# A change to a kernel

A Trainium2 kernel in Tile. Each change is traced through the code before it is run; then its result is given, and at the end why.

## The inputs

From the reference program:

~~~python
D_MODEL = 1024
BATCH = 1
SEQ = 512
DEPTH = 2
N_MIXERS = 2
EPS = 1e-6
LRU_WIDTH = 1280
LRU_BLOCKS = 10
LRU_BLOCK_W = LRU_WIDTH // LRU_BLOCKS
LRU_CONV = 4
LRU_C = 8.0
N_HEADS = 16
HEAD_DIM = 64
N_KV = 4
GROUP = N_HEADS // N_KV
N_BRANCH = 3
CMP_BLOCK = 32
CMP_STRIDE = 16
CMP_HIDDEN = 256
SEL_BLOCK = 64
N_SELECT = 8
WINDOW = 512
Q_BLOCK = 64
FORCED_BONUS = 1e4
NEG = -1e30
Q_COLS = N_HEADS * HEAD_DIM
KV_COLS = 2 * N_KV * HEAD_DIM
NSA_IN = Q_COLS + N_BRANCH * KV_COLS + N_BRANCH * N_HEADS
D_FF = 3072
FFN_CONV = 3
kernel_name = "hybrid_rglru_nsa_convffn"
_drawn_inputs = setup_inputs
def setup_inputs(seed: int = 0) -> dict:
    key = jax.random.key(seed)
    ks = iter(jax.random.split(key, 32))
    n_a = len(range(0, DEPTH, N_MIXERS))
    n_b = len(range(1, DEPTH, N_MIXERS))
    def nrm(shape, scale):
        return jax.random.normal(next(ks), shape, jnp.float32) * scale
    def gain(shape):
        return 1.0 + nrm(shape, 0.05)
    x = nrm((BATCH, SEQ, D_MODEL), 1.0)
    lru_norm_g = gain((n_a, D_MODEL))
    lru_w_in = nrm((n_a, D_MODEL, 2 * LRU_WIDTH), D_MODEL ** -0.5)
    lru_conv_w = nrm((n_a, LRU_CONV, LRU_WIDTH), LRU_CONV ** -0.5)
    lru_conv_b = nrm((n_a, LRU_WIDTH), 0.02)
    lru_gate_w = nrm((n_a, 2, LRU_BLOCKS, LRU_BLOCK_W, LRU_BLOCK_W), LRU_BLOCK_W ** -0.5)
    lru_gate_b = nrm((n_a, 2, LRU_WIDTH), 0.1)
    a_c = jax.random.uniform(next(ks), (n_a, LRU_WIDTH), jnp.float32, 0.9, 0.999)
    s = a_c ** (1.0 / LRU_C)
    lru_a_param = jnp.log(s) - jnp.log1p(-s)
    lru_w_out = nrm((n_a, LRU_WIDTH, D_MODEL), LRU_WIDTH ** -0.5)
    nsa_norm_g = gain((n_b, D_MODEL))
    nsa_w_in = nrm((n_b, D_MODEL, NSA_IN), D_MODEL ** -0.5)
    nsa_cmp_pos = nrm((n_b, 2, CMP_BLOCK, HEAD_DIM), 0.1)
    nsa_cmp_w1 = nrm((n_b, 2, CMP_BLOCK * HEAD_DIM, CMP_HIDDEN), (CMP_BLOCK * HEAD_DIM) ** -0.5)
    nsa_cmp_b1 = nrm((n_b, 2, CMP_HIDDEN), 0.02)
    nsa_cmp_w2 = nrm((n_b, 2, CMP_HIDDEN, HEAD_DIM), CMP_HIDDEN ** -0.5)
    nsa_w_out = nrm((n_b, Q_COLS, D_MODEL), Q_COLS ** -0.5)
    ffn_norm_g = gain((DEPTH, D_MODEL))
    ffn_w_in = nrm((DEPTH, D_MODEL, 2 * D_FF), D_MODEL ** -0.5)
    ffn_conv_w = nrm((DEPTH, FFN_CONV, D_FF), FFN_CONV ** -0.5)
    ffn_conv_b = nrm((DEPTH, D_FF), 0.02)
    ffn_w_out = nrm((DEPTH, D_FF, D_MODEL), D_FF ** -0.5)
    final_norm_g = gain((D_MODEL,))
    return {"x": x, "lru_norm_g": lru_norm_g, "lru_w_in": lru_w_in, "lru_conv_w": lru_conv_w,
            "lru_conv_b": lru_conv_b, "lru_gate_w": lru_gate_w, "lru_gate_b": lru_gate_b,
            "lru_a_param": lru_a_param, "lru_w_out": lru_w_out, "nsa_norm_g": nsa_norm_g,
            "nsa_w_in": nsa_w_in, "nsa_cmp_pos": nsa_cmp_pos, "nsa_cmp_w1": nsa_cmp_w1,
            "nsa_cmp_b1": nsa_cmp_b1, "nsa_cmp_w2": nsa_cmp_w2, "nsa_w_out": nsa_w_out,
            "ffn_norm_g": ffn_norm_g, "ffn_w_in": ffn_w_in, "ffn_conv_w": ffn_conv_w,
            "ffn_conv_b": ffn_conv_b, "ffn_w_out": ffn_w_out, "final_norm_g": final_norm_g}
def setup_inputs(seed=0):
    import zlib
    import numpy as np
    out = dict(_drawn_inputs(seed))
    spreads = {}
    factors = {'lru_gate_b': 3.014, 'nsa_norm_g': 2.73, 'nsa_cmp_b1': 8.0, 'ffn_conv_b': 3.863}
    for name, (base, spread) in spreads.items():
        noise = np.random.default_rng([zlib.crc32(name.encode()), seed]).standard_normal(out[name].shape)
        drawn = base * np.exp(spread * noise) if base else spread * noise
        out[name] = __import__('jax').numpy.asarray(drawn.astype(out[name].dtype))
    for name, factor in factors.items():
        out[name] = (out[name] * factor).astype(out[name].dtype)
    return out
~~~

## The kernel

This version passes the check below. Parts that the changes do not touch are left out, as marked.

~~~python
from contextlib import ExitStack
import numpy as np
import concourse.bass as bass
import concourse.bacc as bacc
import concourse.tile as tile
from concourse import mybir
from concourse.bass_utils import run_bass_kernel_spmd
F32 = mybir.dt.float32
F32R = mybir.dt.float32r
AF = mybir.ActivationFunctionType
ALU = mybir.AluOpType
AX = mybir.AxisListType
NEG = -1e30
NT = 512
KD = 8
NB = 10
NF = 24
DMA = 3
NP = 10
ORD = (3, 0, 2, 1)
BASE = 10
HP = 100
KA, DEF = 8, 5
FILL = ((-.1, .2), (.2, .5), (.66, .8), (.8, 1.), (1., 1.18), (1.18, 1.36), (1.36, 1.54), (1.68, 1.8),
        (1.8, 2.), (2., 2.25), (2.66, 2.8)) + ((2.3, 2.45), (2.45, 2.6)) + tuple(
            (2.8 + .19 * m, 2.99 + .19 * m) for m in range(6))
SLOPE = [2.0 ** (-0.5 * (h + 1)) for h in range(16)]
P_LRUG, P_NSAG, P_FFNG, P_FING = 0, 8, 16, 32
P_CW, P_CB, P_GB, P_AP = 40, 80, 90, 110
P_FW, P_FB = 120, 264
P_B1, P_POS = 312, 316
P_END = 380
C_ID, C_D, C_DC, C_SC, C_ROW, C_ONE, C_SL = 0, 128, 640, 768, 776, 777, 778
C_END = 794
def constants():
    c = np.zeros((128, C_END), np.float32)
    p = np.arange(128)[:, None]
    c[:, C_ID:C_ID + 128] = np.eye(128)
    d = np.arange(512)[None] - 384 - p
    c[:, C_D:C_D + 512] = np.where(d <= 0, d, NEG)
    for i in range(4):
        t = 128 * i + p
        j = np.arange(32)[None]
        dd = np.where((16 * j + 31 <= t) & (j < 31), 16 * j + 15.5 - t, NEG)
        c[:, C_DC + 32 * i:C_DC + 32 * i + 32] = dd
# ... lines 46 to 48 left out
    c[:, C_ROW] = np.arange(128) >= 31
    c[:, C_ONE] = 1.0
    c[:, C_SL:C_SL + 16] = SLOPE
    return c
class Trunk:
    def __init__(self, ctx, tc, a, stages):
        self.ctx, self.tc, self.a, self.stages = ctx, tc, a, stages
        self.nc = tc.nc
        nc = self.nc
        self.T, self.V, self.S, self.G = nc.tensor, nc.vector, nc.scalar, nc.gpsimd
        ep = lambda **k: ctx.enter_context(tc.tile_pool(**k))
        self.cp = ep(name="cp", bufs=1)
        self.wp = ep(name="wp", bufs=2)
        self.np_ = ep(name="np", bufs=2)
    def plan(self):
        a, w = self.a, []
        nsa = (0, 0)
        if "lru" in self.stages:
            gw = lambda n: (a["lru_gate"][n], 256, True)
            for n in range(NB):
                w.append((a["lru_in"][n], 1024, True))
                w.append((a["lru_in"][NB + n], 1024, True))
                if n > 0:
                    w.append(gw(n - 1))
            oa = [(a["lru_oa"][m], 128 * KA, True) for m in range(KD)]
            ob = [(a["lru_ob"][m], 128 * (NB - KA), True) for m in range(KD)]
            w += [gw(NB - 1)] + oa[:DEF] + ob[:DEF]
            for m in range(DEF, KD):
                w += [oa[m], ob[m]]
        for l in range(2):
            if l == 1 and "nsa" in self.stages:
                n0 = len(w)
                w += self.nsa_plan()
                nsa = (n0, len(w) + DMA)
            if f"ffn{l}" in self.stages:
                for f in range(NF):
                    w.append((a["ffn_in"][l, f], 1024, True))
                    w.append((a["ffn_in"][l, NF + f], 1024, True))
                for m in range(KD):
                    for c in range(3):
                        w.append((a["ffn_out"][l, m, c], 1024, True))
        self.ws, self.wi, self.wd, self.wsp = w, 0, 0, 0
        self.wraw, self.wt = {}, {}
        self.wx_in = lambda i: not nsa[0] <= i < nsa[1]
        self.spl = 2
    def wtile(self, i, dt, name):
        if i % 3 == 2 and self.wx_in(i):
            return self.wx.tile([128, 1024], dt, name=name + "x")
        return self.wp.tile([128, 1024], dt, name=name)
    def _dma(self, i):
        src, n, sp = self.ws[i]
        raw = self.wtile(i, F32, "wraw")
        self.nc.sync.dma_start(raw[:, :n], src)
        self.wraw[i] = raw
    def _split(self, i):
        src, n, sp = self.ws[i]
        raw = self.wraw.pop(i)
        hi = self.wtile(i, F32R, "whi")
        lo = self.wtile(i, F32R, "wlo")
        self.S.activation(hi[:, :n], raw[:, :n], AF.Copy)
        self.V.tensor_sub(lo[:, :n], raw[:, :n], hi[:, :n].bitcast(F32))
        self.wt[i] = (hi, lo)
    def w(self):
        i = self.wi
        self.wi += 1
        while self.wd < min(i + DMA, len(self.ws)):
            self._dma(self.wd)
            self.wd += 1
        while self.wsp < min(i + 1 + self.spl, len(self.ws)):
            with self.tc.high_priority(offset=HP):
                self._split(self.wsp)
            self.wsp += 1
        return self.wt.pop(i)
    def mm3(self, ps, wh, wl, xh, xl, first, last):
        mm = self.T.matmul
        mm(ps, wh, xh, start=first, stop=False)
        mm(ps, wh, xl, start=False, stop=False)
        mm(ps, wl, xh, start=False, stop=last)
    def proj(self, ps, w, xs, ks, nk=KD, M=128, off=0):
        hi, lo = w
        for j, k in enumerate(ks):
            xh, xl = xs[k]
            sl = slice(j * M, (j + 1) * M)
            self.mm3(ps, hi[:, sl], lo[:, sl], xh, xl, k == 0, k == nk - 1)
    def tact(self, out, in_, func, **k):
        ins = self.S.activation(out, in_, func, **k)
        ins = getattr(ins, "ins", ins)
        grp = {AF.Tanh: AF.Sigmoid}.get(func, func)
        if grp == self.tgrp:
            deps = [] if self.manual else self.tins[:1]
        else:
            deps, self.tins, self.tgrp = self.tins, [], grp
        for d in deps:
            self.tc.add_manual_dep(ins, d, mybir.DependencyInfo(
                mybir.DependencyClass.NoSync, mybir.DependencyReason.DATA), reason="table order")
        self.tins.append(ins.name)
    def norm_begin(self, gcol):
        self.gcol = gcol
        self.ssum = self.np_.tile([128, NT], F32, name="ssum", bufs=1)
        self.xs = [None] * KD
    def norm_add(self, k, split=True):
        if split:
            self.norm_split(k)
        self.norm_sq(k)
    def norm_split(self, k):
        x = self.x[k]
        g = self.prm[:, self.gcol + k:self.gcol + k + 1]
        xh = self.cp.tile([128, NT], F32R, name=f"xh{k}")
        xl = self.cp.tile([128, NT], F32R, name=f"xl{k}")
        self.S.activation(xh, x, AF.Copy, scale=g)
        self.V.scalar_tensor_tensor(xl, x, g, xh.bitcast(F32), op0=ALU.mult, op1=ALU.subtract)
        self.xs[k] = (xh, xl)
    def norm_sq(self, k):
        x = self.x[k]
        if k == 0:
            self.S.activation(self.ssum, x, AF.Square)
        else:
            sq = self.np_.tile([128, NT], F32, name="sq")
            self.S.activation(sq, x, AF.Square)
            self.V.tensor_add(self.ssum, self.ssum, sq)
    def norm_finish(self, newps):
        T, V = self.T, self.V
        for k in self.sqpend:
            self.norm_sq(k)
        self.sqpend = []
        ps = newps()
        for t in range(4):
            T.matmul(ps[:, t:t + 1], self.ssum[:, 128 * t:128 * t + 128],
                     self.cst[:, C_ONE:C_ONE + 1], start=True, stop=True)
        v = self.np_.tile([128, 4], F32, name="nv", bufs=1)
        V.tensor_scalar(v, ps[:, :4], 1.0 / 1024.0, 1e-6, op0=ALU.mult, op1=ALU.add)
        self.rtok = self.np_.tile([128, 4], F32, name="rtok", bufs=1)
        self.G.tensor_tensor(self.rtok, v, self.mhalf, op=ALU.pow)
    def norm_spread(self, newps):
        T = self.T
        ps = newps()
        for t in range(4):
            T.matmul(ps[:, 128 * t:128 * t + 128], self.rtok[:, t:t + 1].to_broadcast([128, 128]),
                     self.ident, start=True, stop=True)
        self.rbc = self.np_.tile([128, NT], F32, name="rbc", bufs=1)
        self.S.activation(self.rbc, ps, AF.Copy)
    def start(self):
        nc, a = self.nc, self.a
        self.prm = self.cp.tile([128, P_END], F32, name="prm")
        self.cst = self.cp.tile([128, C_END], F32, name="cst")
        self.x = [self.cp.tile([128, NT], F32, name=f"x{k}") for k in range(KD)]
        self.plan()
        self.tins, self.tgrp, self.manual = [], None, False
        self.mhalf = self.cp.tile([128, 4], F32, name="mhalf")
        self.V.memset(self.mhalf, -0.5)
        warm = self.cp.tile([128, 4], F32, name="warm")
        self.S.activation(warm, self.mhalf, AF.Copy)
        nc.scalar.dma_start(self.prm, a["prm"])
        for k in range(KD):
            nc.sync.dma_start(self.x[k], a["x"][k])
            if k in (0, 3):
                self._dma(self.wd)
                self.wd += 1
        nc.scalar.dma_start(self.cst, a["cst"])
        self.ident = self.cst[:, C_ID:C_ID + 128]
    def run(self):
        wx = ExitStack()
        extra = lambda: wx.enter_context(self.tc.tile_pool(name="wx", bufs=1))
        self.wx = extra()
        self.start()
        st = self.stages
        g0 = {"lru": P_LRUG, "ffn0": P_FFNG, "nsa": P_NSAG, "ffn1": P_FFNG + 8}
        seq = [s for s in ("lru", "ffn0", "nsa", "ffn1") if s in st]
        self.norm_begin(g0[seq[0]])
        self.sqpend = list(range(KD))
        for k in range(KD):
            self.norm_split(k)
            if k in (0, 4):
                self._split(self.wsp)
                self.wsp += 1
        for s, nx in zip(seq, seq[1:] + [None]):
            self.next_g = g0[nx] if nx else P_FING
            self.next_split = nx is not None
            if s == "lru":
                self.lru()
            elif s == "nsa":
                wx.close()
                self.spl = 1
                self.nsa()
                self.wx = extra()
                self.spl = 2
            else:
                self.ffn(int(s[-1]))
        if self.next_split or seq[-1][:3] != "ffn":
            with self.tc.tile_pool(name="fin_ps", bufs=2, space=bass.MemoryType.PSUM) as fp:
                for _ in self.final(slice(0, NT), lambda: fp.tile([128, NT], F32, name="acc")):
                    pass
        wx.close()
    def resid(self, m, ps, last=True):
        self.V.tensor_add(self.x[m], ps, self.x[m])
        if last:
            if m == 0:
                self.norm_begin(self.next_g)
            self.norm_add(m, self.next_split)
    def final(self, ts, newps, sq=None):
        T, V, prm = self.T, self.V, self.prm
        n = (ts.stop - ts.start) // 128
        parts = [self.ssum[:, ts]] + ([sq] if sq is not None else [])
        ps = newps()
        for t in range(n):
            for j, p in enumerate(parts):
                T.matmul(ps[:, t:t + 1], p[:, 128 * t:128 * t + 128], self.cst[:, C_ONE:C_ONE + 1],
                         start=(j == 0), stop=(j == len(parts) - 1))
        v = self.np_.tile([128, 4], F32, name="fv")
        V.tensor_scalar(v[:, :n], ps[:, :n], 1.0 / 1024.0, 1e-6, op0=ALU.mult, op1=ALU.add)
        rt = self.np_.tile([128, 4], F32, name="frt")
        self.G.tensor_tensor(rt[:, :n], v[:, :n], self.mhalf[:, :n], op=ALU.pow)
        yield
        ps = newps()
        for t in range(n):
            T.matmul(ps[:, 128 * t:128 * t + 128], rt[:, t:t + 1].to_broadcast([128, 128]),
                     self.ident, start=True, stop=True)
        for k in range(KD):
            x = self.x[k][:, ts]
            if "raw" not in self.stages:
                V.scalar_tensor_tensor(x, x, prm[:, P_FING + k:P_FING + k + 1], ps[:, :128 * n],
                                       op0=ALU.mult, op1=ALU.mult)
            (self.nc.scalar if k % 2 else self.nc.sync).dma_start(self.a["out"][k][:, ts], x)
    def lru(self):
        S, V, G, T, prm = self.S, self.V, self.G, self.T, self.prm
        with ExitStack() as s:
            hp = s.enter_context(self.tc.tile_pool(name="lru_h", bufs=1))
            p = s.enter_context(self.tc.tile_pool(name="lru_t", bufs=2))
            acc = s.enter_context(self.tc.tile_pool(name="lru_ps", bufs=6, space=bass.MemoryType.PSUM))
            col = lambda c: prm[:, c:c + 1]
            newacc = lambda: acc.tile([128, NT], F32, name="acc")
            py, px, pg = {}, {}, {}
            y, xc, xcs, r, ig, u, sq = {}, {}, {}, {}, {}, {}, {}
            hy = {}
            def project(d, n):
                d[n] = acc.tile([128, NT], F32, name="acc")
                self.proj(d[n], self.w(), self.xs, range(KD))
            def yev(n):
                y[n] = hp.tile([128, NT], F32R, name=f"hh{n}").bitcast(F32)
                V.tensor_mul(y[n], py[n], self.rbc)
            def conv(n):
                xr = p.tile([128, NT], F32, name="xr")
                V.tensor_mul(xr, px[n], self.rbc)
                xc[n] = p.tile([128, NT], F32, name="xc", bufs=3)
                S.activation(xc[n], xr, AF.Identity, scale=col(P_CW + 30 + n), bias=col(P_CB + n))
                for k in (2, 1, 0):
                    d = 3 - k
                    V.scalar_tensor_tensor(xc[n][:, d:], xr[:, :NT - d], col(P_CW + 10 * k + n),
                                           xc[n][:, d:], op0=ALU.mult, op1=ALU.add)
                ch = p.tile([128, NT], F32R, name="ch")
                cl = p.tile([128, NT], F32R, name="cl")
                S.activation(ch, xc[n], AF.Copy)
                V.tensor_sub(cl, xc[n], ch.bitcast(F32))
                xcs[n] = (ch, cl)
            def gate_mm(n):
                hi, lo = self.w()
                pg[n] = []
                for j in range(2):
                    ps = acc.tile([128, NT], F32, name="pg", bufs=2)
                    sl = slice(128 * j, 128 * j + 128)
                    self.mm3(ps, hi[:, sl], lo[:, sl], *xcs[n], True, True)
                    pg[n].append(ps)
            def gate_act(n):
                r[n] = hp.tile([128, NT], F32R, name=f"hl{n}").bitcast(F32)
                ig[n] = p.tile([128, NT], F32, name="ig", bufs=6)
                self.tact(r[n], pg[n][0], AF.Sigmoid, bias=col(P_GB + n))
                self.tact(ig[n], pg[n][1], AF.Sigmoid, bias=col(P_GB + 10 + n))
                u[n] = p.tile([128, NT], F32, name="u", bufs=6)
                self.tact(u[n], r[n], AF.Tanh, scale=self.sp[:, 0, n:n + 1])
                G.tensor_mul(ig[n], ig[n], xc[n])
            def exps(ns):
                for n in ns:
                    self.tact(r[n], r[n], AF.Exp, scale=self.sp[:, 1, n:n + 1])
            def sqrts(ns):
                for n in ns:
                    sq[n] = p.tile([128, NT], F32, name="sqr", bufs=5)
                    self.tact(sq[n], u[n], AF.Sqrt)
            def gelus(ns):
                for n in ns:
                    self.tact(y[n], y[n], AF.Gelu_apprx_tanh)
            def back1(n):
                V.scalar_tensor_tensor(u[n], r[n], 1.0, u[n], op0=ALU.add, op1=ALU.mult)
                S.activation(r[n], u[n], AF.Copy, scale=-1.0, bias=1.0)
                V.tensor_mul(ig[n], ig[n], sq[n])
            def back2(n):
                V.scalar_tensor_tensor(ig[n], r[n], 1.0, ig[n], op0=ALU.add, op1=ALU.mult)
                V.tensor_tensor_scan(u[n], r[n], ig[n], 0.0, op0=ALU.mult, op1=ALU.add)
                G.tensor_mul(u[n], u[n], y[n])
            def back3(n):
                hh = hp.tile([128, NT], F32R, name=f"hh{n}")
                hl = hp.tile([128, NT], F32R, name=f"hl{n}")
                S.activation(hh, u[n], AF.Copy)
                V.tensor_sub(hl, u[n], hh.bitcast(F32))
                hy[n] = (hh, hl)
            groups = [[n, n + 1] for n in range(0, NB, 2)]
            late = []
            def at(d, *fs):
                while len(late) <= d:
                    late.append([])
                late[d] += fs
            def tick():
                if late:
                    for f in late.pop(0):
                        f()
            def burst(ns):
                at(0, lambda: exps(ns))
                at(1, lambda: sqrts(ns))
                at(2, lambda: gelus(ns))
                for j, n in enumerate(ns):
                    at(2 + j, lambda n=n: back1(n))
                    at(3 + j, lambda n=n: back2(n))
                    at(4 + j, lambda n=n: back3(n))
            last = {g[-1]: g for g in groups}
            for n in range(NB):
                project(py, n)
                if n > 0:
                    conv(n - 1)
                if n > 1:
                    gate_act(n - 2)
                    if n - 2 in last:
                        burst(last[n - 2])
                tick()
                project(px, n)
                if n > 0:
                    gate_mm(n - 1)
                if n == 0:
                    self.norm_finish(newacc)
                    self.norm_spread(newacc)
                    self.sp = self.softplus(hp)
                yev(n)
                tick()
            def outp(ps, ks):
                hi, lo = self.w()
                for j, k in enumerate(ks):
                    sl = slice(j * 128, j * 128 + 128)
                    self.mm3(ps, hi[:, sl], lo[:, sl], *hy[k], k == 0, k == NB - 1)
            conv(NB - 1)
            gate_act(NB - 2)
            if NB - 2 in last:
                burst(last[NB - 2])
# ... lines 389 to 396 left out
            for m in range(DEF):
                po[m] = acc.tile([128, NT], F32, name="acc")
# ... lines 399 to 402 left out
            for m in range(DEF, KD):
                po[m] = acc.tile([128, NT], F32, name="acc")
# ... lines 405 to 407 left out
    def softplus(self, hp):
        V, S = self.V, self.S
        t = lambda nm: hp.tile([128, NB], F32, name="sp_" + nm)
        z, nz, mx, ab, ex = t("z"), t("nz"), t("mx"), t("ab"), t("ex")
        V.tensor_scalar(z, self.prm[:, P_AP:P_AP + NB], -1.0, None, op0=ALU.mult)
        V.tensor_scalar(mx, z, 0.0, None, op0=ALU.max)
        V.scalar_tensor_tensor(ab, z, -1.0, z, op0=ALU.mult, op1=ALU.max)
        self.tact(ex, ab, AF.Exp, scale=-1.0)
        d, q, q2, po = t("d"), t("q"), t("q2"), t("po")
        V.tensor_scalar(d, ex, 2.0, None, op0=ALU.add)
        V.reciprocal(d, d)
        V.tensor_mul(q, ex, d)
        V.tensor_mul(q2, q, q)
        V.tensor_scalar(po, q2, 2.0 / 17.0, 2.0 / 15.0, op0=ALU.mult, op1=ALU.add)
        for k in (13, 11, 9, 7, 5, 3, 1):
            V.tensor_mul(po, po, q2)
            V.tensor_scalar(po, po, 2.0 / k, None, op0=ALU.add)
        V.tensor_mul(po, po, q)
        V.tensor_add(po, po, mx)
        sp = hp.tile([128, 2, NB], F32, name="sp")
        V.tensor_scalar(sp[:, 0], po, 4.0, None, op0=ALU.mult)
        V.tensor_scalar(sp[:, 1], po, -8.0, None, op0=ALU.mult)
        return sp
    def ffn(self, l):
        S, V, prm = self.S, self.V, self.prm
        col = lambda c: prm[:, c:c + 1]
        with ExitStack() as s:
            hp = s.enter_context(self.tc.tile_pool(name=f"ffn_h{l}", bufs=1))
            p = s.enter_context(self.tc.tile_pool(name=f"ffn_t{l}", bufs=2))
            acc = s.enter_context(self.tc.tile_pool(name=f"ffn_ps{l}", bufs=8, space=bass.MemoryType.PSUM))
            h = []
            for f in range(NF):
                pa = acc.tile([128, NT], F32, name="acc")
                self.proj(pa, self.w(), self.xs, range(KD))
                newacc = lambda: acc.tile([128, NT], F32, name="acc")
                if f == 0:
                    self.norm_finish(newacc)
                pb = acc.tile([128, NT], F32, name="acc")
                self.proj(pb, self.w(), self.xs, range(KD))
                if f == 0:
                    self.norm_spread(newacc)
                ar = p.tile([128, NT], F32, name="ar")
                V.tensor_mul(ar, pa, self.rbc)
                t = p.tile([128, NT], F32, name="t")
                c = P_FW + 72 * l + f
# ... lines 453 to 458 left out
                b = p.tile([128, NT], F32, name="b")
                V.tensor_mul(b, pb, self.rbc)
                V.tensor_mul(b, b, t)
                hh = hp.tile([128, NT], F32R, name=f"fh{f}")
                hl = hp.tile([128, NT], F32R, name=f"fl{f}")
                S.activation(hh, b, AF.Copy)
                V.tensor_sub(hl, b, hh.bitcast(F32))
                h.append((hh, hl))
            for m in range(KD if self.next_split else KD - 1):
                ps = newacc()
                for c in range(3):
                    self.proj(ps, self.w(), h, range(8 * c, 8 * c + 8), nk=NF)
                self.resid(m, ps)
            if not self.next_split:
                m = KD - 1
                ws = [self.w() for c in range(3)]
                fin = iter(())
                for hf in range(2):
                    ts = slice(256 * hf, 256 * hf + 256)
                    hs = [(a[:, ts], b[:, ts]) for a, b in h]
                    ps = newacc()
                    for c in range(3):
                        self.proj(ps[:, :256], ws[c], hs, range(8 * c, 8 * c + 8), nk=NF)
                        next(fin, None)
                    V.tensor_add(self.x[m][:, ts], ps[:, :256], self.x[m][:, ts])
                    sq = self.np_.tile([128, NT], F32, name="sq")
                    S.activation(sq[:, :256], self.x[m][:, ts], AF.Square)
                    fin = self.final(ts, newacc, sq[:, :256])
                for _ in fin:
                    pass
    def nsa_plan(self):
        a = self.a
        i = lambda m: (a["nsa_in"][m], 1024, True)
        w = [i(m) for m in (8, 9, 10, 11)]
        w += [(a["nsa_v"][c], 1024, True) for c in range(4)]
        w += [(a["nsa_g"], 384, True)]
        w += [i(m) for m in (12, 14, 0, 1)]
        w += [i(m) for m in (2, 3, 13, 15, 4, 5, 6, 7)]
        w += [(a["nsa_out"][h, m], 512, True) for h in range(2) for m in range(KD)]
        return w
    def nsa(self):
        S, V, G, T, prm, cst = self.S, self.V, self.G, self.T, self.prm, self.cst
        tc, a = self.tc, self.a
        with ExitStack() as s:
            kp = s.enter_context(tc.tile_pool(name="nsa_k", bufs=1))
            qp = s.enter_context(tc.tile_pool(name="nsa_q", bufs=4))
            K2h = [kp.tile([128, 2, NT], F32R, name=f"K2h{g}") for g in range(4)]
            K2l = [kp.tile([128, 2, NT], F32R, name=f"K2l{g}") for g in range(4)]
            V2 = kp.tile([128, 4, 2, 4, 128], F32R, name="V2")
            Kch = kp.tile([128, 4, 32], F32R, name="Kch")
            Kcl = kp.tile([128, 4, 32], F32R, name="Kcl")
            Vc = kp.tile([128, 4, 128], F32R, name="Vc")
            gtok = kp.tile([128, 4, 48], F32, name="gtok")
            Q = {}
            def project():
                ps = newacc()
                self.proj(ps, self.w(), self.xs, range(KD))
                return ps
            def q_parts(m, ps):
                st = {}
                def qn():
                    st["qn"] = qp.tile([128, NT], F32, name="qn", bufs=1)
                    V.scalar_tensor_tensor(st["qn"], ps(), cst[:, C_SC + m:C_SC + m + 1], self.rbc,
                                           op0=ALU.mult, op1=ALU.mult)
                def ahi():
                    qa = Q[2 * m] = qp.tile([128, NT], F32R, name="qa")
                    S.activation(qa[:64], st["qn"][:64], AF.Copy)
                def bhi():
                    qb = Q[2 * m + 1] = qp.tile([128, NT], F32R, name="qb")
                    S.activation(qb[64:], st["qn"][64:], AF.Copy)
                def alo():
                    qa = Q[2 * m]
                    V.tensor_sub(qa[64:], st["qn"][:64], qa[:64].bitcast(F32))
                def blo():
                    qb = Q[2 * m + 1]
                    V.tensor_sub(qb[:64], st["qn"][64:], qb[64:].bitcast(F32))
                return [(0, "V", qn), (1, "S", ahi), (2, "S", bhi), (2, "V", alo), (3, "V", blo)]
            def k_parts(br, j, ps):
                st = {}
                def kn():
                    st["kn"] = qp.tile([128, NT], F32, name="qn", bufs=1)
                    V.tensor_mul(st["kn"], ps(), self.rbc)
                def hi(gg, o):
                    S.activation(K2h[2 * j + gg][64 * o:64 * o + 64, br], st["kn"][64 * gg:64 * gg + 64], AF.Copy)
                def lo(gg, o):
                    g = 2 * j + gg
                    V.tensor_sub(K2l[g][64 * o:64 * o + 64, br], st["kn"][64 * gg:64 * gg + 64],
                                 K2h[g][64 * gg:64 * gg + 64, br].bitcast(F32))
                r = [(0, "V", kn)]
                for n, (gg, o) in enumerate(((0, 0), (1, 1), (0, 1), (1, 0))):
                    r.append((1 + n, "S", lambda gg=gg, o=o: hi(gg, o)))
                    r.append((2 + n, "V", lambda gg=gg, o=o: lo(gg, o)))
                return r
            def q_tile(m):
                ps = project()
                for d, e, f in q_parts(m, lambda: ps):
                    f()
            def k_tile(br, j):
                ps = project()
                for d, e, f in k_parts(br, j, lambda: ps):
                    f()
            cs = s.enter_context(ExitStack())
            cp = cs.enter_context(tc.tile_pool(name="nsa_c", bufs=1))
            accp = cs.enter_context(tc.tile_pool(name="nsa_acc", bufs=4, space=bass.MemoryType.PSUM))
            newacc = lambda: accp.tile([128, NT], F32, name="acc")
            vps = cs.enter_context(tc.tile_pool(name="nsa_vps", bufs=1, space=bass.MemoryType.PSUM))
            Gt = [cp.tile([128, 16, 4, 31], F32, name=f"G{kv}") for kv in range(2)]
            for kv in range(2):
                for j in range(2):
                    ps = project()
                    if kv == 0 and j == 0:
                        self.norm_finish(newacc)
                        self.norm_spread(newacc)
                    t0 = cp.tile([128, NT], F32, name="t0", bufs=2)
                    V.tensor_mul(t0, ps, self.rbc)
                    tv = t0.rearrange("p (c l) -> p l c", l=16)
                    for gg in range(2):
                        b = 64 * gg
                        for par in range(2):
                            ob = 64 * par
                            for hf in range(2):
                                src = tv[b:b + 64, par::2, hf:hf + 31]
                                pc = P_POS + 32 * kv + 16 * par + 8 * hf
                                pos = prm[b:b + 64, pc:pc + 8].unsqueeze(2).to_broadcast([64, 8, 31])
                                eng = V if hf == 0 else G
                                eng.tensor_add(Gt[kv][ob:ob + 64, 8 * hf:8 * hf + 8, 2 * j + gg, :],
                                               src, pos)
            pv = [vps.tile([128, NT], F32, name=f"v{t}") for t in range(4)]
            for c in range(4):
                hi, lo = self.w()
                for kk in range(2):
                    k = 2 * c + kk
                    xh, xl = self.xs[k]
                    sl = slice(512 * kk, 512 * kk + 512)
                    for t in range(4):
                        ts = slice(128 * t, 128 * t + 128)
                        T.matmul(pv[t], xh[:, ts], hi[:, sl], start=(k == 0), stop=False)
                        T.matmul(pv[t], xh[:, ts], lo[:, sl], start=False, stop=False)
                        T.matmul(pv[t], xl[:, ts], hi[:, sl], start=False, stop=(k == 7))
            for t in range(4):
                rt = self.rtok[:, t:t + 1]
                pvv = pv[t].rearrange("p (b g d) -> p b g d", b=2, g=4)
                hi = V2[:, t, :, :, 0:64]
                S.activation(hi, pvv, AF.Copy, scale=rt)
                V.scalar_tensor_tensor(V2[:, t, :, :, 64:128], pvv, rt, hi.bitcast(F32),
                                       op0=ALU.mult, op1=ALU.subtract)
            hi, lo = self.w()
            pg = newacc()
            for k in range(KD):
                xh, xl = self.xs[k]
                sl = slice(48 * k, 48 * k + 48)
                self.mm3(pg[:48], hi[:, sl], lo[:, sl], xh, xl, k == 0, k == 7)
            gT = qp.tile([128, NT], F32, name="qn", bufs=1)
            V.tensor_mul(gT[:48], pg[:48], self.rbc[:48])
            self.tact(gT[:48], gT[:48], AF.Sigmoid)
            pt = newacc()
            for t in range(4):
                T.transpose(pt[:, 48 * t:48 * t + 48], gT[:48, 128 * t:128 * t + 128], self.ident[:48, :48])
            V.tensor_copy(gtok, pt[:, :192].rearrange("p (t c) -> p t c", t=4))
            V.tensor_scalar(gtok[:, 0, 0:16], gtok[:, 0, 0:16], cst[:, C_ROW:C_ROW + 1], None, op0=ALU.mult)
            for br in range(2):
                k_tile(br, 0)
            hid = []
            w1 = []
            for kv in range(2):
                pm = [newacc() for _ in range(2)]
                for c in range(4):
                    raw = cp.tile([128, 1024], F32, name="w1", bufs=3)
                    self.nc.sync.dma_start(raw, a["cmp_w1"][kv, c])
                    for jj in range(4):
                        j = 4 * c + jj
                        for m in range(2):
                            T.matmul(pm[m][:, :124], raw[:, 256 * jj + 128 * m:256 * jj + 128 * m + 128],
                                     Gt[kv][:, j].rearrange("p g c -> p (g c)"),
                                     start=(j == 0), stop=(j == 15))
                hd = cp.tile([128, 2, 4, 32], F32, name=f"hid{kv}")
                V.memset(hd[:, :, :, 31:32], 0.0)
                for m in range(2):
                    self.tact(hd[:, m, :, :31], pm[m][:, :124].rearrange("p (g c) -> p g c", g=4),
                              AF.Gelu_apprx_tanh, bias=prm[:, P_B1 + 2 * kv + m:P_B1 + 2 * kv + m + 1])
                hid.append(hd)
            w2 = cp.tile([128, 512], F32, name="w2")
            self.nc.sync.dma_start(w2, a["cmp_w2"])
            pk = newacc()
            for m in range(2):
                T.matmul(pk[:, :128], w2[:, 128 * m:128 * m + 128],
                         hid[0][:, m].rearrange("p g c -> p (g c)"), start=(m == 0), stop=(m == 1))
            Kcf = Kch.rearrange("p g c -> p (g c)")
            S.activation(Kcf, pk[:, :128], AF.Copy)
            V.tensor_sub(Kcl.rearrange("p g c -> p (g c)"), pk[:, :128], Kcf.bitcast(F32))
            hv4 = cp.tile([128, 2, 4, 4, 32], F32, name="hv4")
            for m in range(2):
                V.tensor_copy(hv4[:, m], hid[1][:, m].unsqueeze(2).to_broadcast([128, 4, 4, 32]))
            pk = newacc()
            for g in range(4):
                for m in range(2):
                    T.matmul(pk[:, 64 * g:64 * g + 64], hv4[:, m, g].rearrange("p r c -> p (r c)"),
                             w2[:, 256 + 128 * m:256 + 128 * m + 64], start=(m == 0), stop=(m == 1))
            pkv = pk[:, :256].rearrange("p (g d) -> p g d", g=4)
            S.activation(Vc[:, :, :64], pkv, AF.Copy)
            V.tensor_sub(Vc[:, :, 64:], pkv, Vc[:, :, :64].bitcast(F32))
            q_tile(0)
            q_tile(1)
            cs.close()
            ap_ = s.enter_context(tc.tile_pool(name="nsa_a", bufs=2))
            ps_ = s.enter_context(tc.tile_pool(name="nsa_ps", bufs=1, space=bass.MemoryType.PSUM))
            newT = lambda: ps_.tile([128, NT], F32, name="pT", bufs=3)
            newS = lambda: ps_.tile([128, NT], F32, name="pS", bufs=2)
            newP = lambda dt: ap_.tile([128, NT], dt, name="P", bufs=NP)
            oT = {}
            Vz = ap_.tile([128, 4, 128], F32R, name="Vz", bufs=1)
            G.memset(Vz.bitcast(F32), 0.0)
            todo = {}
            def at(step, eng, f):
                todo.setdefault(step, {}).setdefault(eng, []).append(f)
            Pc, Ps, Po = {}, {}, {}
            afill = lambda: ps_.tile([128, NT], F32, name="fill", bufs=1)
            def compressed(g, s0, d):
# ... lines 677 to 679 left out
                def qk(i):
                    if i == 0:
                        st["pc"] = afill()
                    for r in range(4):
                        lq = Q[4 * g + r][:, 128 * i:128 * i + 128]
                        co = st["pc"][:, 128 * i + 32 * r:128 * i + 32 * r + 32]
                        T.matmul(co, lq, Kch[:, g], start=True, stop=False)
                        T.matmul(co, lq, Kcl[:, g], start=False, stop=True)
                def add():
                    st["X"] = ap_.tile([128, NT], F32, name="X", bufs=1)
                    dt = cst[:, C_DC:C_DC + 128].rearrange("p (i c) -> p i c", c=32)
                    V.tensor_add(v4(st["X"]), v4(st["pc"]), dt.unsqueeze(2).to_broadcast([128, 4, 4, 32]))
                def mx():
                    st["mx"] = ap_.tile([128, 16], F32, name="mx", bufs=1)
                    V.reduce_max(st["mx"], v3(st["X"]), axis=AX.X)
                def sub():
                    V.tensor_sub(v3(st["X"]), v3(st["X"]), st["mx"].unsqueeze(2).to_broadcast([128, 16, 32]))
                def slope():
                    sl = cst[:, C_SL + 4 * g:C_SL + 4 * g + 4].unsqueeze(2).to_broadcast([128, 4, 32])
                    for i in range(4):
                        G.tensor_mul(v4(st["X"])[:, i], v4(st["X"])[:, i], sl)
                def norm():
                    sm = st["sm"] = ap_.tile([128, 4, 4], F32, name="smc", bufs=1)
                    V.reduce_sum(sm.rearrange("p i r -> p (i r)"), v3(st["X"]), axis=AX.X)
                    V.reciprocal(sm, sm)
                    V.tensor_mul(sm, sm, gtok[:, :, 4 * g:4 * g + 4])
                def scale():
                    sm = st["sm"].rearrange("p i r -> p (i r)").unsqueeze(2)
                    G.tensor_mul(v3(st["X"]), v3(st["X"]), sm.to_broadcast([128, 16, 32]))
                def tr():
                    st["pt"] = newT()
                    for i in range(4):
                        ts = slice(128 * i, 128 * i + 128)
                        T.transpose(st["pt"][:, ts], st["X"][:, ts], self.ident)
                def hi():
                    ph = ap_.tile([128, NT], F32R, name="ch", bufs=1)
                    S.activation(ph, st["pt"], AF.Copy)
                    Pc[g] = [ph]
                def lo():
                    pl = ap_.tile([128, NT], F32R, name="cl", bufs=1)
                    V.tensor_sub(pl, st["pt"], Pc[g][0].bitcast(F32))
                    Pc[g].append(pl)
                    for r in range(4):
                        q = slice(32 * r, 32 * r + 32)
                        V.tensor_copy(Vz[q, r], Vc[q, g].bitcast(F32))
# ... lines 725 to 737 left out
            def scores(u, steps):
# ... lines 739 to 744 left out
                def qk(b):
                    st["sp", b] = newS()
                    for r in range(b * per, b * per + per):
                        lq = Q[4 * g + r][:, qs]
                        so = st["sp", b][:, n * (r % per):n * (r % per) + n]
                        T.matmul(so, lq, K2h[g][:, br, :n], start=True, stop=False)
                        T.matmul(so, lq, K2l[g][:, br, :n], start=False, stop=True)
                def red(b):
                    if b == 0:
                        st["sm"] = ap_.tile([128, 4], F32, name="sm", bufs=3)
                        st["nm"] = ap_.tile([128, 4], F32, name="nm")
                        st["c"] = ap_.tile([128, 4], F32, name="c", bufs=3)
                    pt = newP(F32)
                    for r in range(b * per, b * per + per):
                        o = n * (r % per)
                        Ps[u].append(pt[:, o:o + n])
                        V.tensor_tensor_reduce(pt[:, o:o + n], st["sp", b][:, o:o + n],
                                               cst[:, C_D + 384 - 128 * i:C_D + 512], -SLOPE[4 * g + r],
                                               3e38, ALU.add, ALU.min, accum_out=st["nm"][:, r:r + 1])
                def ex(b):
                    for r in range(b * per, b * per + per):
                        pp = Ps[u][r]
                        self.tact(pp, pp, AF.Exp, scale=-1.0, bias=st["nm"][:, r:r + 1],
                                  accum_out=st["sm"][:, r:r + 1])
                def cc(r0, r1):
                    c = st["c"][:, r0:r1]
                    gc = 16 * (br + 1) + 4 * g
                    V.reciprocal(c, st["sm"][:, r0:r1])
                    V.tensor_mul(c, c, gtok[:, i, gc + r0:gc + r1])
                def sc(r):
                    G.tensor_scalar(Ps[u][r], Ps[u][r], st["c"][:, r:r + 1], 1.0, op0=ALU.mult, op1=ALU.mult)
# ... lines 776 to 789 left out
            def values(u, steps):
# ... lines 791 to 793 left out
                def tr(kt):
                    st["t", kt] = newT()
                    for r in range(4):
                        T.transpose(st["t", kt][:, 128 * r:128 * r + 128],
                                    Ps[u][r][:, 128 * kt:128 * kt + 128], self.ident)
                def hi(kt):
                    st["h", kt] = ap_.tile([128, NT], F32R, name="ph", bufs=3)
                    S.activation(st["h", kt], st["t", kt], AF.Copy)
                def lo(kt):
                    st["l", kt] = self.np_.tile([128, NT], F32R, name="sq")
                    V.tensor_sub(st["l", kt], st["t", kt], st["h", kt].bitcast(F32))
                def pv(kt):
                    if br == 0 and kt == 0:
                        Po[g, i] = ps_.tile([128, NT], F32, name="pO", bufs=2)
                    po = Po[g, i]
                    last = br == 1 and kt == i
                    T.matmul(po, V2[:, kt, br, g], st["h", kt], start=(br == 0 and kt == 0), stop=False)
                    if last:
                        for r in range(4):
                            for pc in Pc[g]:
                                T.matmul(po[:, 128 * r:128 * r + 128], Vz[:, r], pc[:, qs],
                                         start=False, stop=False)
                    T.matmul(po, V2[:, kt, br, g], st["l", kt], start=False, stop=last)
# ... lines 817 to 825 left out
                def tmp():
                    st["tmp"] = self.np_.tile([128, 4, 128], F32, name="ssum", bufs=1)
                    S.activation(st["tmp"][:64], pov()[64:], AF.Copy)
                def add():
                    st["o"] = ap_.tile([128, 2, 128], F32, name="Ou", bufs=1)
                    for e in range(2):
                        V.tensor_add(st["o"][64 * e:64 * e + 64], pov()[:64, e::2], st["tmp"][:64, e::2])
                def ohi():
                    if g not in oT:
                        pl_, hn, ln = (ap_, f"oh{g}", f"ol{g}") if g < 2 else (kp, f"K2h{g - 2}", f"K2l{g - 2}")
                        oT[g] = (pl_.tile([128, 2, NT], F32R, name=hn, bufs=1),
                                 pl_.tile([128, 2, NT], F32R, name=ln, bufs=1))
                    S.activation(oT[g][0][:, :, qs], st["o"], AF.Copy)
                def olo():
                    oh, ol = oT[g]
                    V.tensor_sub(ol[:, :, qs], st["o"], oh[:, :, qs].bitcast(F32))
# ... lines 842 to 845 left out
            def proj_in(kind, x):
                def run(steps):
                    st = {}
                    def ch(k):
                        if k == 0:
                            st["ps"], st["w"] = afill(), self.w()
                        hi, lo = st["w"]
                        sl = slice(128 * k, 128 * k + 128)
                        self.mm3(st["ps"], hi[:, sl], lo[:, sl], *self.xs[k], k == 0, k == KD - 1)
                    for k in range(KD):
                        at(steps[k], "T", lambda k=k: ch(k))
                    s1 = steps[-1] + 1
                    if kind == "q":
                        parts = q_parts(x, lambda: st["ps"])
                    else:
                        parts = k_parts(*x, lambda: st["ps"])
                    for d, e, f in parts:
                        at(s1 + d, e, f)
                return KD, run
            def proj_out(hf, m, newps):
                def run(steps):
                    st = {}
                    def ch(j):
                        if j == 0:
                            st["ps"], st["w"] = newps(), self.w()
                        hi, lo = st["w"]
                        sl = slice(128 * j, 128 * j + 128)
                        oh, ol = oT[2 * hf + j // 2]
                        self.mm3(st["ps"], hi[:, sl], lo[:, sl], oh[:, j % 2], ol[:, j % 2], j == 0, j == 3)
                    for j in range(4):
                        at(steps[j], "T", lambda j=j: ch(j))
                    at(steps[-1] + 1, "V", lambda: self.resid(m, st["ps"], last=(hf == 1)))
# ... lines 878 to 938 left out
def body(tc, a, stages=("lru", "ffn0", "nsa", "ffn1")):
    with ExitStack() as ctx:
        Trunk(ctx, tc, a, stages).run()
# ... lines 942 to 948 left out
    prm = [col(f["lru_norm_g"][0]), col(f["nsa_norm_g"][0]), col(f["ffn_norm_g"][0]),
           col(f["ffn_norm_g"][1]), col(f["final_norm_g"])]
# ... lines 951 to 985 left out
def kernel(**inputs):
    nc = bacc.Bacc("TRN2", target_bir_lowering=False, num_devices=1)
    arrays, a = {}, {}
    for name, v in pack(inputs).items():
        arrays[f"in_{name}_dram"] = v
        a[name] = nc.dram_tensor(f"in_{name}_dram", v.shape, mybir.dt.from_np(v.dtype),
                                 kind="ExternalInput").ap()
    a["out"] = nc.dram_tensor("out_0_dram", (8, 128, 512), F32, kind="ExternalOutput").ap()
# ... lines 994 to 999 left out
~~~

## The check

Each version is built for the chip and then run in the instruction-level simulator with its race detector on. The run must end, and the outputs must be finite and agree with the reference within bounds. A version can fail by a data race, a semaphore race, a deadlock, NaN or inf, wrong values, a read of memory that it has not written, or a refusal by the build. The simulator fills memory that was never written with NaN and refuses most reads of bytes that still belong to an earlier tile. Tile gives a tile its slot at its first write; tiles of one tag take their slots in the order in which the code first writes them, while other ready work may be reordered; a deadlock over slots is found when the kernel is built.

## Change 1, to the kernel above

~~~diff
--- before.py
+++ after.py
@@ -16,6 +16,8 @@
 NB = 10
 NF = 24
 DMA = 3
+WARM = 10
+KG = 4
 NP = 10
 ORD = (3, 0, 2, 1)
 BASE = 10
@@ -68,8 +70,10 @@
             for n in range(NB):
                 w.append((a["lru_in"][n], 1024, True))
                 w.append((a["lru_in"][NB + n], 1024, True))
-                if n > 0:
+                if n > 1:
                     w.append(gw(n - 1))
+                if n == 1:
+                    w.append(gw(0))
             oa = [(a["lru_oa"][m], 128 * KA, True) for m in range(KD)]
             ob = [(a["lru_ob"][m], 128 * (NB - KA), True) for m in range(KD)]
             w += [gw(NB - 1)] + oa[:DEF] + ob[:DEF]
@@ -98,15 +102,17 @@
     def _dma(self, i):
         src, n, sp = self.ws[i]
         raw = self.wtile(i, F32, "wraw")
-        self.nc.sync.dma_start(raw[:, :n], src)
         self.wraw[i] = raw
+        if i > 0:
+            self.nc.sync.dma_start(raw[:, :n], src)
     def _split(self, i):
         src, n, sp = self.ws[i]
         raw = self.wraw.pop(i)
         hi = self.wtile(i, F32R, "whi")
         lo = self.wtile(i, F32R, "wlo")
-        self.S.activation(hi[:, :n], raw[:, :n], AF.Copy)
-        self.V.tensor_sub(lo[:, :n], raw[:, :n], hi[:, :n].bitcast(F32))
+        for c in ([slice(0, n // 2), slice(n // 2, n)] if i == 0 else [slice(0, n)]):
+            self.S.activation(hi[:, c], raw[:, c], AF.Copy)
+            self.V.tensor_sub(lo[:, c], raw[:, c], hi[:, c].bitcast(F32))
         self.wt[i] = (hi, lo)
     def w(self):
         i = self.wi
@@ -149,7 +155,7 @@
     def norm_add(self, k, split=True):
         if split:
             self.norm_split(k)
-        self.norm_sq(k)
+        self.norm_sq(k, k == 0)
     def norm_split(self, k):
         x = self.x[k]
         g = self.prm[:, self.gcol + k:self.gcol + k + 1]
@@ -158,9 +164,9 @@
         self.S.activation(xh, x, AF.Copy, scale=g)
         self.V.scalar_tensor_tensor(xl, x, g, xh.bitcast(F32), op0=ALU.mult, op1=ALU.subtract)
         self.xs[k] = (xh, xl)
-    def norm_sq(self, k):
+    def norm_sq(self, k, first):
         x = self.x[k]
-        if k == 0:
+        if first:
             self.S.activation(self.ssum, x, AF.Square)
         else:
             sq = self.np_.tile([128, NT], F32, name="sq")
@@ -168,13 +174,13 @@
             self.V.tensor_add(self.ssum, self.ssum, sq)
     def norm_finish(self, newps):
         T, V = self.T, self.V
-        for k in self.sqpend:
-            self.norm_sq(k)
-        self.sqpend = []
         ps = newps()
+        parts = [self.ssum] + ([self.ssum2] if self.ssum2 is not None else [])
+        self.ssum2 = None
         for t in range(4):
-            T.matmul(ps[:, t:t + 1], self.ssum[:, 128 * t:128 * t + 128],
-                     self.cst[:, C_ONE:C_ONE + 1], start=True, stop=True)
+            for j, s in enumerate(parts):
+                T.matmul(ps[:, t:t + 1], s[:, 128 * t:128 * t + 128], self.cst[:, C_ONE:C_ONE + 1],
+                         start=(j == 0), stop=(j == len(parts) - 1))
         v = self.np_.tile([128, 4], F32, name="nv", bufs=1)
         V.tensor_scalar(v, ps[:, :4], 1.0 / 1024.0, 1e-6, op0=ALU.mult, op1=ALU.add)
         self.rtok = self.np_.tile([128, 4], F32, name="rtok", bufs=1)
@@ -198,14 +204,27 @@
         self.V.memset(self.mhalf, -0.5)
         warm = self.cp.tile([128, 4], F32, name="warm")
         self.S.activation(warm, self.mhalf, AF.Copy)
-        nc.scalar.dma_start(self.prm, a["prm"])
+        self._dma(0)
+        src, n, _ = self.ws[0]
+        h0, h1 = slice(0, n // 2), slice(n // 2, n)
+        nc.scalar.dma_start(self.prm[:, :P_CW], a["prm"][:, :P_CW])
+        nc.sync.dma_start(self.wraw[0][:, h0], src[:, h0])
         for k in range(KD):
             nc.sync.dma_start(self.x[k], a["x"][k])
-            if k in (0, 3):
-                self._dma(self.wd)
-                self.wd += 1
+            if k == 1:
+                nc.sync.dma_start(self.wraw[0][:, h1], src[:, h1])
+            if k == 4:
+                self._dma(1)
+                self.wd = 2
         nc.scalar.dma_start(self.cst, a["cst"])
+        nc.scalar.dma_start(self.prm[:, P_CW:], a["prm"][:, P_CW:])
         self.ident = self.cst[:, C_ID:C_ID + 128]
+    def warm_up(self, newps, n):
+        z = self.np_.tile([128, NT], F32R, name="ssum", bufs=1)
+        self.V.memset(z.bitcast(F32), 0.0)
+        ps = newps()
+        for _ in range(n):
+            self.T.matmul(ps, z[:, :128], z, start=True, stop=True)
     def run(self):
         wx = ExitStack()
         extra = lambda: wx.enter_context(self.tc.tile_pool(name="wx", bufs=1))
@@ -215,9 +234,16 @@
         g0 = {"lru": P_LRUG, "ffn0": P_FFNG, "nsa": P_NSAG, "ffn1": P_FFNG + 8}
         seq = [s for s in ("lru", "ffn0", "nsa", "ffn1") if s in st]
         self.norm_begin(g0[seq[0]])
-        self.sqpend = list(range(KD))
+        self.ssum2 = self.np_.tile([128, NT], F32, name="rbc", bufs=1)
         for k in range(KD):
             self.norm_split(k)
+            if k < KG:
+                sq = self.ssum2 if k == 0 else self.np_.tile([128, NT], F32, name="sq")
+                self.G.tensor_mul(sq, self.x[k], self.x[k])
+                if k > 0:
+                    self.G.tensor_add(self.ssum2, self.ssum2, sq)
+            else:
+                self.norm_sq(k, k == KG)
             if k in (0, 4):
                 self._split(self.wsp)
                 self.wsp += 1
@@ -277,6 +303,7 @@
             acc = s.enter_context(self.tc.tile_pool(name="lru_ps", bufs=6, space=bass.MemoryType.PSUM))
             col = lambda c: prm[:, c:c + 1]
             newacc = lambda: acc.tile([128, NT], F32, name="acc")
+            self.warm_up(newacc, WARM)
             py, px, pg = {}, {}, {}
             y, xc, xcs, r, ig, u, sq = {}, {}, {}, {}, {}, {}, {}
             hy = {}
@@ -360,7 +387,8 @@
                     at(4 + j, lambda n=n: back3(n))
             last = {g[-1]: g for g in groups}
             for n in range(NB):
-                project(py, n)
+                if n != 1:
+                    project(py, n)
                 if n > 0:
                     conv(n - 1)
                 if n > 1:
@@ -373,6 +401,7 @@
                     gate_mm(n - 1)
                 if n == 0:
                     self.norm_finish(newacc)
+                    project(py, 1)
                     self.norm_spread(newacc)
                     self.sp = self.softplus(hp)
                 yev(n)
~~~

### Trace

1. The hunks, in order.
- Constants: adds `WARM = 10` and `KG = 4`.
- `plan`: the `gw(n - 1)` append is split into `n > 1` and `n == 1`.
- `_dma`: registers `wraw[i]` first and issues its DMA only for `i > 0`.
- `_split`: for i == 0 works in two column halves of `whi`/`wlo`.
- `norm_add`/`norm_sq`: a `first` flag replaces `k == 0`.
- `norm_finish`: drops `sqpend` and sums `ssum` and an optional `ssum2` in PSUM columns 0..3 of an `acc` tile.
- `start`: weight 0 is loaded in halves and `prm` in two column ranges; `_dma(1)` moves to k == 4.
- `warm_up`: new; takes a tile of pool `np`, tag `ssum`, bufs=1, and one `newps()` tile.
- `run`: `ssum2` takes tag `rbc`, bufs=1; GpSimd squares k = 0..3, ScalarE and VectorE handle k = 4..7.
- `lru`: calls `self.warm_up(newacc, WARM)` after the pools open; `project(py, 1)` moves between `norm_finish` and `norm_spread` of trip 0.

2. `plan` against the calls of `self.w()`. At n=0 the list gets in[0], in[10]. At n=1: in[1], in[11], then gw(0). At n=2: in[2], in[12], gw(1). The old condition gave the same list. Consumers: trip 0 takes py0 (in[0]), px0 (in[10]), then `project(py, 1)` (in[1]). Trip 1 skips the projection, takes px1 (in[11]), then `gate_mm(0)` (gw(0)). Trip 2 takes in[2], in[12], gw(1). Trip 9 takes in[9], in[19], gw(8), and `[gw(NB - 1)]` follows. Every index matches. `conv(0)` still comes after `px[0]` exists, and `yev(1)` finds `py[1]`.

3. Is weight 0 fully written before it is split? `_dma(0)` makes the tile without a write. `self.wraw[0][:, h0]` writes columns 0..511 and, at k == 1, `self.wraw[0][:, h1]` writes 512..1023. Both are traced in `start`, before `_split(0)` in `run`. The split reads 0..511 and 512..1023. `_dma(1)` sets up index 1 and `self.wd = 2`, so the next `w()` starts at `_dma(2)`. `self.wsp` reaches 2 by the splits at k 0 and 4. Each byte has its writer.

4. `prm`: columns 0..39 come first, 40..379 after. `norm_split` reads `self.gcol + k` = 0..7, within the first range. `P_GB`, `P_CW` and `P_AP` lie in the second, whose DMA is traced in `start` ahead of `lru`. Tile derives the waits, so the split range is covered by `nc.scalar.dma_start(self.prm[:, P_CW:], ...)`.

5. The square sums. For k=0 GpSimd writes `ssum2`; k=1,2,3 write a `sq` tile and add it in place. k=4 has `norm_sq(4, True)`, so ScalarE writes `ssum`; k=5,6,7 add. All operands are fp32 in SBUF, legal for GpSimd's multiply and add; GpSimd cannot access PSUM. The total is squares 0..3 plus 4..7, all eight. In `norm_finish` each column t has j=0 with start=True and j=1 with start=False, adjacent. Column t+1's start clears bits in the bank, but column t is already complete and its data stays. Later norms have `self.ssum2 = None` and one part, with `norm_sq(k, k == 0)` as before.

6. Does `ssum2` on tag `rbc` block the real `rbc`? Its last reader is a matmul in `norm_finish`. The real `rbc` is first written by `self.S.activation(self.rbc, ps, AF.Copy)`, which already depends on `rtok`, which depends on those matmuls. The release precedes the need, so this tag makes no cycle.

7. The warm-up operands. `z.bitcast(F32)` is set to zero across 512 columns. The matmul has a 128-column stationary operand, a 512-column moving operand and an fp32 output of 2 KiB, one PSUM bank. Dtype and width are legal. Nothing reads the product.

8. Who holds the slot that `z` needs? `norm_begin` makes `self.ssum` with `name="ssum", bufs=1`. Its first write is the Square at k == KG in `run`'s loop, before `self.lru()` is entered. `z` is `self.np_.tile([128, NT], F32R, name="ssum", bufs=1)`: same pool, same tag, one slot. Its first write, the memset, comes later in code order. The slot therefore goes to `ssum` and `z` must wait for its release.

9. When is `ssum` released? The release depends on all its accessors. The remaining ones are in `norm_finish`: `for j, s in enumerate(parts): T.matmul(ps[:, t:t + 1], s[:, 128 * t:128 * t + 128], ...)`. These are traced in trip 0 after the warm-up, `project(py, 0)` and `project(px, 0)`. So memset(z) waits for the four `norm_finish` matmuls that read `ssum`.

10. Could the scheduler place those four matmuls before the warm-up, as ready work? They do not read `z`, so data alone allows it. Their destination is the test. `ps = newps()` in `norm_finish` is `newacc()`, tag `acc` of `lru_ps`. In code order the first writes of `acc` are: warm-up ps (1), py0 (2), px0 (3), `norm_finish` ps (4), py1 (5), `norm_spread` ps (6). First writes of one tag keep code order, so tile 4 cannot be written until tile 1 has been. Tile 1's first write is `self.T.matmul(ps, z[:, :128], z, ...)`, which needs memset(z).

11. The chain closes on itself: memset(z) needs the `ssum` slot; that slot needs the `norm_finish` matmuls; those need the first write of `acc` tile 4; that must follow the first write of `acc` tile 1; that is a matmul reading `z`. Six `acc` slots do not help, because the obstacle is the tag's order and not a lack of banks. The projections of py0 and px0 are held behind tile 1 too, so no other work breaks the chain.

12. Is there an ordering in which `z` comes first? That would need the Square at k = 4 to be traced after `warm_up`. `run` finishes `for k in range(KD)` before the `if s == "lru"` branch, and tags keep code order, so it cannot.

13. Remaining place: the `acc` count after the move. Tiles 1 to 6 fill the six slots, and tile 1 has no reader after its matmuls. The next `acc` tile is px1, after `yev(0)` has read py0. No second cycle arises there, provided the first were absent.

14. Weighing: the weight order, split loads, square sums and the `rbc` tag all close. The cycle of step 11 does not depend on timing and arises before any projection runs. The forecast is a deadlock over the single `ssum` slot, found while the kernel is built.

Verdict before the run: it deadlocks (chance of passing: 8 in 100).

### Result

The version deadlocked.

~~~text
DeadlockException: Deadlock detected!
Tile ssum_170 (needed by I-171, InstMemset from kernel.py::224) is waiting for a slot of tag 'ssum' (without tag= or offset=, a tile's tag is its name) of pool 'np' (bufs=1); all of that tag's slots are held by ssum_97.
Tile wraw_377 (needed by I-378, InstDMACopy from kernel.py::107) is waiting for a slot of tag 'wraw' (without tag= or offset=, a tile's tag is its name) of pool 'wp' (bufs=2); all of that tag's slots are held by wraw_215, wraw_259.
Tile whi_217 (needed by I-219, InstActivation from kernel.py::114) is waiting for a slot of tag 'whi' (without tag= or offset=, a tile's tag is its name) of pool 'wp' (bufs=2); all of that tag's slots are held by whi_104, whi_136.
Tile wrawx_443 (needed by I-444, InstDMACopy from kernel.py::107) is waiting for a slot of tag 'wrawx' (without tag= or offset=, a tile's tag is its name) of pool 'wx' (bufs=1); all of that tag's slots are held by wrawx_347.
Tile whix_349 (needed by I-351, InstActivation from kernel.py::114) is waiting for a slot of tag 'whix' (without tag= or offset=, a tile's tag is its name) of pool 'wx' (bufs=1); all of that tag's slots are held by whix_186.
If the tiles on a line above must be live at the same time, raise bufs= for their tag or give some of them another tag.
  line 1023, in kernel: with tile.TileContext(nc) as tc:
~~~

## Trying a fix

Steps 8 to 11 found this: ssum_170 is `z`, whose memset at kernel.py::224 waits on tag `ssum` of pool `np` (bufs=1), held by ssum_97, the norm's sum. `z` needs a slot free at that point; `hh9` of `lru_h` is idle until `yev(9)`.

~~~diff
--- before.py
+++ after.py
@@ -220,6 +220,6 @@
         nc.scalar.dma_start(self.prm[:, P_CW:], a["prm"][:, P_CW:])
         self.ident = self.cst[:, C_ID:C_ID + 128]
-    def warm_up(self, newps, n):
-        z = self.np_.tile([128, NT], F32R, name="ssum", bufs=1)
+    def warm_up(self, pool, newps, n):
+        z = pool.tile([128, NT], F32R, name=f"hh{NB - 1}")
         self.V.memset(z.bitcast(F32), 0.0)
         ps = newps()
@@ -304,5 +304,5 @@
             col = lambda c: prm[:, c:c + 1]
             newacc = lambda: acc.tile([128, NT], F32, name="acc")
-            self.warm_up(newacc, WARM)
+            self.warm_up(hp, newacc, WARM)
             py, px, pg = {}, {}, {}
             y, xc, xcs, r, ig, u, sq = {}, {}, {}, {}, {}, {}, {}
~~~

`z` becomes the first tile of tag `hh9`, so its memset waits for no norm tile, and the ten matmuls can write `acc` tile 1. They release `z` long before `y[9]` claims the slot. The tile has that tag's shape and dtype, so SBUF use stays equal. The six `acc` tiles fit as step 13 counted. What remains is a hidden fault in the moved projection or the weight slots; the order of `self.w()` makes that unlikely. Chance of passing: 88 in 100.

The patched version passed the check.

The run confirms that the cycle is gone and no second fault shows in the check; the patched version was not run on a chip. The patch cures the fault: the only order it adds is that `y[9]` waits for the warm-up matmuls. It gives up no part of the change. A tag of its own for `z` would also remove the wait, at 2 KiB more per partition; no run shows whether that fits. No run tested the change's other hunks alone.

## Why change 1 failed

By the check's rule, tiles of one tag are first written in code order. A tile that waits for the single slot of its tag therefore must not have a reader that makes the first write of its output, where that output precedes, in its own tag, a tile on whose write that slot's release depends. Before the change `norm_finish` read the same single `ssum`, but no matmul ahead of it in the `acc` order read another tile of that tag.

On a chip. The build stops while the instructions are being ordered, so no program exists and nothing reaches a chip.

The trace in hindsight. Steps 8 to 11 decided it, and they hold. Recounting the first writes of `acc` gives the same six tiles for six slots, and the weight order of step 2 and the eight squares of step 5 recount correctly too. The trace named no second fault. The patched version keeps the split loads, the `ssum2` on tag `rbc` and the moved projection, so the check accepts them in that version. The trace used no left-out line for the cycle.

To carry over. When a change adds a tile to a tag whose slots are all in use at that point, as with a bufs=1 tag, find who holds the slot, list the accesses that must finish before its release, and see whether any of them writes, or depends on a write of, a tile ordered after one that the new tile's reader must write first.
